# A change to a kernel

A Trainium2 kernel in raw Bass. Each change is traced through the code before it is run; then its result is given, and at the end why.

## The inputs

From the reference program:

~~~python
D_MODEL = 1024
BATCH = 1
SEQ = 2048
DEPTH = 1
CHUNK = 64
HEAD_DIM = 64
N_HEADS_A = 8
KV_A = 2
GROUP_A = N_HEADS_A // KV_A
WINDOW = 128
WINDOW_CHUNKS = WINDOW // CHUNK
N_HEADS_B = 8
Q_BLOCK = 128
WIDTH_A = N_HEADS_A * HEAD_DIM
WIDTH_B = N_HEADS_B * HEAD_DIM
MIX_WIDTH = WIDTH_A + WIDTH_B
D_FF = ((8 * D_MODEL + 3 * 256 - 1) // (3 * 256)) * 256
SPLITS = (WIDTH_A, KV_A * HEAD_DIM, KV_A * HEAD_DIM, WIDTH_B, WIDTH_B, WIDTH_B, N_HEADS_B)
IN_COLS = sum(SPLITS)
EPS = 1e-6
ATTN_SCALE = HEAD_DIM ** -0.5
NEG_INF = -1e30
kernel_name = 'hybrid_swa_sink_fox_adaln_block'
_drawn_inputs = setup_inputs
def setup_inputs(seed: int = 0) -> dict:
    key = jax.random.key(seed)
    ks = jax.random.split(key, 16)
    nrm = jax.random.normal
    D = D_MODEL
    return {
        'x': nrm(ks[0], (BATCH, SEQ, D), jnp.float32),
        'c': nrm(ks[1], (BATCH, D), jnp.float32),
        'w_ada': nrm(ks[2], (DEPTH, D, 6 * D), jnp.float32) * D ** -0.5,
        'b_ada': 0.02 * nrm(ks[3], (DEPTH, 6 * D), jnp.float32),
        'g_norm_mix': 1.0 + 0.02 * nrm(ks[4], (DEPTH, D), jnp.float32),
        'w_in': nrm(ks[5], (DEPTH, D, IN_COLS), jnp.float32) * D ** -0.5,
        'b_forget': jax.random.uniform(ks[6], (DEPTH, N_HEADS_B), jnp.float32, 1.0, 4.0),
        'sinks': 0.5 * nrm(ks[7], (DEPTH, N_HEADS_A), jnp.float32),
        'g_grp_a': 1.0 + 0.02 * nrm(ks[8], (DEPTH, WIDTH_A), jnp.float32),
        'g_grp_b': 1.0 + 0.02 * nrm(ks[9], (DEPTH, WIDTH_B), jnp.float32),
        'w_out': nrm(ks[10], (DEPTH, MIX_WIDTH, D), jnp.float32) * MIX_WIDTH ** -0.5,
        'g_norm_ffn': 1.0 + 0.02 * nrm(ks[11], (DEPTH, D), jnp.float32),
        'w_gate_up': nrm(ks[12], (DEPTH, D, 2 * D_FF), jnp.float32) * D ** -0.5,
        'w_down': nrm(ks[13], (DEPTH, D_FF, D), jnp.float32) * D_FF ** -0.5,
        'g_final': 1.0 + 0.02 * nrm(ks[14], (D,), jnp.float32),
    }
def setup_inputs(seed=0):
    import zlib
    import numpy as np
    out = dict(_drawn_inputs(seed))
    spreads = {}
    factors = {'g_norm_mix': 4.794,
     'sinks': 8.0,
     'g_grp_a': 7.115,
     'g_grp_b': 7.728,
     'g_norm_ffn': 4.846,
     'g_final': 2.917}
    for name, (base, spread) in spreads.items():
        noise = np.random.default_rng([zlib.crc32(name.encode()), seed]).standard_normal(out[name].shape)
        drawn = base * np.exp(spread * noise) if base else spread * noise
        out[name] = __import__('jax').numpy.asarray(drawn.astype(out[name].dtype))
    for name, factor in factors.items():
        out[name] = (out[name] * factor).astype(out[name].dtype)
    return out
~~~

## The kernel

This version passes the check below. Parts that the changes do not touch are left out, as marked.

~~~python
from contextlib import ExitStack
import concourse.bass as bass
from concourse import mybir
from concourse.alu_op_type import AluOpType as ALU
F32 = mybir.dt.float32
F32R = mybir.dt.float32r
ACT = mybir.ActivationFunctionType
AXX = mybir.AxisListType.X
P = 128
D = 1024
S = 2048
HD = 64
HA, KVA, HB = 8, 2, 8
GA = HA // KVA
WA, WB = HA * HD, HB * HD
DFF = 2816
EPS = 1e-6
START = 128
# ... lines 19 to 22 left out
RT = S // P
RG = 512
NRG = S // RG
TPG = RG // P
FT = DFF // P
QA0, KA0, VA0 = 0, WA, WA + KVA * HD
QB0 = VA0 + KVA * HD
KB0, VB0, FG0 = QB0 + WB, QB0 + 2 * WB, QB0 + 3 * WB
IN_COLS = FG0 + HB
PT = FG0 // P
# ... lines 33 to 35 left out
class Core:
    def __init__(self, nc, stack):
        self.nc, self.stack, self.stage_sems = nc, stack, []
# ... lines 39 to 44 left out
    def sbuf(self, name, shape, dt=F32, stack=None):
        return (stack or self.stack).enter_context(self.nc.sbuf_tensor(name, shape, dt))
    def banks(self, name, n, stack):
        return [stack.enter_context(self.nc.psum_tensor(f"{name}{i}", [P, RG], F32)) for i in range(n)]
    def sem(self, name):
        self.stage_sems.append(self.nc.alloc_semaphore(name=name))
# ... lines 51 to 66 left out
def f32(ap):
    return ap.bitcast(F32)
def stage_modulation(k, c, w_ada, vectors, ident_in, ones_in):
    nc = k.nc
    CH, SL = 12, 4
    with ExitStack() as st:
# ... lines 73 to 76 left out
        w = [k.sbuf(f"w_ada{s}", [P, DT, RG], stack=st) for s in range(SL)]
        row = k.sbuf("mod_row", [1, CH * RG], stack=st)
# ... lines 79 to 89 left out
        with nc.Block() as block:
            @block.sync
            def _(sp):
# ... lines 93 to 98 left out
                with sp.Fori(0, CH // SL) as i:
                    for s in range(SL):
                        sp.wait_ge(prod[s], START + i)
                        sp.dma_start(w[s][:, :, :], w_view[:, :, bass.ds((i * SL + s) * RG, RG)]).then_inc(w_in[s], 16)
# ... lines 103 to 107 left out
            def _(pe):
# ... lines 109 to 121 left out
                for j in range(48):
                    last = nc.tensor.matmul(small[1][:, j:j + 1], row[0:1, j * P:(j + 1) * P], k.ident[0:1, 0:1],
# ... lines 124 to 126 left out
            def _(dve):
# ... lines 128 to 131 left out
                with dve.Fori(0, CH // SL) as i:
                    for s in range(SL):
                        dve.wait_ge(prod[s], START + i + 1)
                        nc.vector.tensor_copy(row[0:1, bass.ds((i * SL + s) * RG, RG)], acc[s][0:1, :]).then_inc(row_ready[s], 1)
# ... lines 136 to 142 left out
def stage_input_norm(k, x, eps, h_hi, h_lo, stack):
    nc = k.nc
    NS = 2 * TPG
    with ExitStack() as st:
# ... lines 147 to 151 left out
        h = [k.sbuf(f"h_f32{s}", [P, RG], stack=st) for s in range(2)]
# ... lines 153 to 155 left out
        tr_done, h_ready, hi_ready, lo_ready = (k.sem("n_" + n) for n in ("t", "h", "hi", "lo"))
        x_rows = x.rearrange("o (t p) d -> (o t) p d", p=P)
        start_counts(k)
        with nc.Block() as block:
            @block.sync
            def _(sp):
                with sp.Fori(0, NRG // 2) as i:
                    for s in range(NS):
                        sp.wait_ge(tr_done, START + i * 2 * DT)
                        sp.dma_start(xs[s][:, :], x_rows[bass.ds(i * NS + s, 1), :, :].rearrange("o p d -> p (o d)"))\
                          .then_inc(x_in[s], 16)
            @block.scalar
            def _(act):
                with act.Fori(0, NRG // 2) as i:
                    for r in range(2):
# ... lines 171 to 177 left out
                        g = slice(r * TPG, (r + 1) * TPG)
# ... lines 179 to 200 left out
            def _(dve):
                with dve.Fori(0, NRG // 2) as i:
                    for r in range(2):
                        g = slice(r * TPG, (r + 1) * TPG)
# ... lines 205 to 210 left out
                        rows = bass.ds((i * 2 + r) * RG, RG)
                        for t in range(DT):
                            n = r * DT + t
                            dve.wait_ge(h_ready, START + i * 2 * DT + n + 1)
                            nc.vector.tensor_copy(h_hi[:, t, rows], h[n % 2][:, :]).then_inc(hi_ready, 1)
                            dve.wait_ge(hi_ready, START + i * 2 * DT + n + 1)
                            nc.vector.tensor_sub(h_lo[:, t, rows], h[n % 2][:, :], f32(h_hi[:, t, rows]))\
# ... lines 218 to 222 left out
def stage_projection(k, w_in, b_forget, h_hi, h_lo, proj, nf_dram):
    nc = k.nc
    with ExitStack() as st:
# ... lines 226 to 232 left out
        out = [k.sbuf(f"proj_out{s}", [P, S], stack=st) for s in range(2)]
        acc = [k.banks(f"proj_acc{s}_", NRG, st) for s in range(2)]
        logit, soft = out[0][0:HB, :], out[1][0:HB, :]
        one = k.sbuf("one_f", [HB, S], stack=st)
# ... lines 237 to 242 left out
        with nc.Block() as block:
            @block.sync
            def _(sp):
# ... lines 246 to 248 left out
                with sp.Fori(0, PT // 2) as i:
                    for s in range(2):
                        sp.wait_ge(w_lo[s], START + i)
                        sp.dma_start(raw[s][:, :, :], w_view[:, :, bass.ds((i * 2 + s) * P, P)]).then_inc(w_ld[s], 16)
            @block.tensor
            def _(pe):
                pe.wait_ge(f_split, START + 2)
                for r in range(NRG):
                    for t in range(DT):
                        a = slice(r * RG, (r + 1) * RG)
# ... lines 259 to 261 left out
                with pe.Fori(0, PT // 2) as i:
                    for s in range(2):
# ... lines 264 to 267 left out
                        for r in range(NRG):
                            a = slice(r * RG, (r + 1) * RG)
# ... lines 270 to 274 left out
            def _(act):
                act.wait_ge(f_in, START + 32)
                for r in range(NRG):
                    act.wait_ge(f_acc, START + r + 1)
                    nc.scalar.activation(logit[:, r * RG:(r + 1) * RG], acc[1][r][0:HB, :], ACT.Identity,
# ... lines 280 to 289 left out
                with act.Fori(0, PT // 2) as i:
                    for s in range(2):
                        act.wait_ge(saved[s], START + i * 16)
                        for r in range(NRG):
                            act.wait_ge(done[s], START + i * NRG + r + 1)
                            nc.scalar.activation(out[s][:, r * RG:(r + 1) * RG], acc[s][r][:, :], ACT.Copy)\
                              .then_inc(copied[s], 1)
                        act.wait_ge(copied[s], START + (i + 1) * NRG)
                        act.dma_start(proj[bass.ds((i * 2 + s) * P, P), :], out[s][:, :]).then_inc(saved[s], 16)
# ... lines 299 to 321 left out
                with dve.Fori(1, PT // 2) as i:
                    for s in range(2):
                        split(i, s)
def stage_attention_b(k, proj, nf_dram, mask_in, y):
    nc = k.nc
    NP = HB // 2
    units = [(hh, g) for hh in range(2) for g in (3, 2, 1, 0)]
    NU, UH = len(units), len(units) // 2
# ... lines 330 to 340 stand in the diff
        k_lo = [k.sbuf(f"bk_lo{s}", [P, S], F32R, stack=st) for s in range(2)]
        v_st = [k.sbuf(f"bv{s}", [P, RT, P], F32R, stack=st) for s in range(2)]
        nf = [k.sbuf(f"b_nf{s}", [P, S], stack=st) for s in range(2)]
        pf = [k.sbuf(f"b_pf{s}", [P, RT], stack=st) for s in range(2)]
        bias = [k.sbuf(f"b_bias{s}", [P, S], stack=st) for s in range(2)]
        mask = k.sbuf("b_mask", [P, P], stack=st)
        prob = [[k.sbuf(f"b_p{s}_{t}", [P, S], stack=st) for t in range(TPG)] for s in range(2)]
        mx = k.sbuf("b_mx", [P, TPG], stack=st)
        m8 = k.sbuf("b_m8", [P, 2], stack=st)
# ... lines 350 to 357 stand in the diff
        y_out = k.sbuf("b_y_out", [P, RT, 2 * HD], stack=st)
        sc = k.banks("b_sc", SB, st)
        tp = k.banks("b_tp", TB, st)
        oacc = k.banks("b_oacc", 1, st)[0]
        yt = k.banks("b_yt", 1, st)[0]
        vt = k.banks("b_vt", 1, st)[0]
        names = ("mask_in", "sc_done", "sc_used", "bias_row", "bias_ready", "mx", "neg_m", "exp", "tp_done",
                 "hi_ready", "lo_ready", "o_done", "ot_ready", "yt_done", "half", "ysum", "y_ready", "rden")
        (mask_ld, sc_done, sc_used, bias_row, bias_ready, mx_ready, neg_ready, exp_done, tp_done, hi_ready, lo_ready,
# ... lines 367 to 370 left out
        names = ("qk_in", "v_in", "qk_hi", "qk_ready", "pf", "vt_done", "v_hi", "v_lo")
        qk_ld, v_ld, qk_hi, qk_ready, pf_ready, vt_done, v_hi, v_lo = (k.sem("b_" + n) for n in names)
        def tiles_to(u):
            return K0[u + 1] if u >= 0 else K0[u + 1 + NU] - NK
        def turn(i, prepare, step, end):
            for u in range(NU):
                for m in range(n_tiles[u]):
                    step(i, u, m)
                    if u % UH == 1 and 1 <= m < 1 + PIECES:
                        hh = 1 - u // UH
                        prepare(i * 2 + (1 if hh else 2), hh, m - 1, i * NK + (0 if hh else K0[UH]),
                                i * NT + (0 if hh else UH * TPG), i + (1 if hh else 2))
            end(i)
        def share(u, m):
            if not u:
                return range(0)
            lag = 1 if n_tiles[u] == TPG else 2
            n, of = n_tiles[u - 1], n_tiles[u] - lag
            return range(max(0, m - lag) * n // of, max(0, m + 1 - lag) * n // of)
        start_counts(k)
        with nc.Block() as block:
# ... lines 392 to 402 stand in the diff
                    sp.dma_start(nf[hh][:, :], nf_dram[bass.ds(h, 1), :].to_broadcast([P, S])).then_inc(nf_ld[hh], 16)
                sp.dma_start(mask[:, :], mask_in).then_inc(mask_ld, 16)
                load(0, 0, 0, 0)
                with sp.Fori(0, NP) as i:
                    load(i * 2 + 1, i * 2 + 1, 1, i * NT)
                    load((i * 2 + 2) % HB, i * 2 + 2, 0, i * NT + UH * TPG)
            @block.gpsimd
            def _(pool):
                pool.wait_ge(mask_ld, START + 16)
                with pool.Fori(0, NP) as i:
                    for u, (hh, g) in enumerate(units):
                        if u % UH == 0:
                            pool.wait_ge(nf_ld[hh], START + (i + 1) * 16)
                            pool.wait_ge(pf_ready, START + i * 2 + hh + 1)
                        for t in range(TPG):
                            n, q = u * TPG + t, g * TPG + t
                            ub, tb = (n - 2) // TPG, (n - 2) % TPG
                            c = tiles_to(ub - 1) + (tb + 1) * (units[ub][1] + 1)
                            wait_apart(pool, passed[0], sc_used, START + i * NK + c)
                            b = bias[n % 2]
                            nc.gpsimd.tensor_scalar(b[:, 0:(q + 1) * P], nf[hh][:, 0:(q + 1) * P], 1.0, pf[hh][:, q:q + 1],
                                                    ALU.mult, ALU.add).then_inc(bias_row, 1)
                            pool.wait_ge(bias_row, START + i * NT + n + 1)
                            nc.gpsimd.tensor_tensor(b[:, q * P:(q + 1) * P], b[:, q * P:(q + 1) * P], mask[:, :], ALU.add)\
                              .then_inc(bias_ready, 1)
# ... lines 428 to 434 stand in the diff
                    wait_apart(pe, passed[2], v_lo, START + m * 2 + b)
                    for j in range(8):
                        last = nc.tensor.transpose(vt[:, j * HD:(j + 1) * HD], v_in[:, (b * 8 + j) * P:(b * 8 + j + 1) * P],
                                                   k.ident[0:HD, 0:HD])
                    last.then_inc(vt_done, 1)
                def scores(i, u, m):
                    hh, g = units[u]
                    t, c = m // (g + 1), m % (g + 1)
                    q, n = g * TPG + t, K0[u] + m
                    if u % UH == 0 and m == 0:
                        pe.wait_ge(qk_ready, START + i * 4 + hh * 2 + 2)
                    w = RG if c < g else (t + 1) * P
                    pe.wait_ge(sc_used, START + i * NK + (n - SB + 1 if n >= SB else 0))
                    a, b = slice(q * P, (q + 1) * P), slice(c * RG, c * RG + w)
                    nc.tensor.matmul(sc[n % SB][:, 0:w], q_st[hh][:, a], k_hi[hh][:, b], start=True, stop=False)
                    nc.tensor.matmul(sc[n % SB][:, 0:w], q_st[hh][:, a], k_lo[hh][:, b], start=False, stop=True)\
                      .then_inc(sc_done, 1)
                def transposes(i, u, j):
                    g, n = units[u][1], K0[u] + j
                    if j == 0:
                        pe.wait_ge(exp_done, START + i * NT + (u + 1) * TPG)
                    pe.wait_ge(lo_ready, START + i * NK + n - TB + 1)
                    for t in range(max(0, j - g * TPG), TPG):
                        last = nc.tensor.transpose(tp[n % TB][:, t * P:(t + 1) * P],
                                                   prob[u % 2][t][:, j * P:(j + 1) * P], k.ident[:, :])
                    last.then_inc(tp_done, 1)
                def products(i, u, j):
                    hh, g = units[u]
                    n = K0[u] + j
                    c0 = max(0, j - g * TPG) * P
                    if j == 0:
                        pe.wait_ge(ot_ready, START + i * NU + u)
# ... lines 467 to 474 stand in the diff
                    pe.wait_ge(sum_ready, START + i * NU + u)
# ... lines 476 to 496 stand in the diff
                with pe.Fori(0, NP) as i:
                    turn(i, prepare, step, end)
# ... lines 499 to 505 stand in the diff
                    act.wait_ge(o_done, START + tiles)
                    nc.scalar.activation(v_st[hh][:, b * 8:(b + 1) * 8, 0:HD],
                                         vt[:, :].rearrange("p (j d) -> p j d", d=HD), ACT.Copy).then_inc(v_hi, 1)
                def exps(i, n):
                    u, t = n // TPG, n % TPG
                    w = (units[u][1] * TPG + t + 1) * P
                    if t == 0:
                        act.wait_ge(rden_ready, START + i * NU + u - 1)
                    act.wait_ge(neg_ready, START + i * NT + n + 1)
                    nc.scalar.activation(prob[u % 2][t][:, 0:w], prob[u % 2][t][:, 0:w], ACT.Exp,
                                         bias=neg_m[:, n % 2:n % 2 + 1], scale=SCALE,
                                         accum_out=den[:, u % 2, t:t + 1]).then_inc(exp_done, 1)
                def part(i, u, js):
                    g = units[u][1]
                    for j in js:
                        n = K0[u] + j
# ... lines 522 to 528 stand in the diff
                    nc.scalar.activation(ot[:, :], oacc[:, :], ACT.Copy).then_inc(ot_ready, 1)
                def finish(i, u):
                    act.wait_ge(yt_done, START + i * NU + u + 1)
                    act.wait_ge(sum_ready, START + i * NU + u)
                    nc.scalar.activation(y_half[:, :, :], yt[:, :].rearrange("p (t c) -> p t c", c=P)[:, :, HD:P],
# ... lines 534 to 551 stand in the diff
                    act.dma_start(y[:, bass.ds(WA + i * P, P)].rearrange("(t p) c -> p t c", p=P), y_out[:, :, :])\
                       .then_inc(y_saved, 16)
                for piece in range(PIECES):
                    prepare(0, 0, piece, 0, 0, 1)
                with act.Fori(0, NP) as i:
                    turn(i, prepare, step, end)
                act.wait_ge(y_saved, START + NP * 16)
# ... lines 559 to 577 stand in the diff
                                                -1.0, None, ALU.mult).then_inc(pf_ready, 1)
                    if b >= 0:
                        dve.wait_ge(v_hi, START + m * 2 + b + 1)
                        v = v_st[hh][:, b * 8:(b + 1) * 8, :]
                        nc.vector.tensor_sub(v[:, :, HD:P], vt[:, :].rearrange("p (j d) -> p j d", d=HD),
                                             f32(v[:, :, 0:HD])).then_inc(v_lo, 1)
                def logits(i, u, m):
                    g = units[u][1]
                    t, c = m // (g + 1), m % (g + 1)
                    n, x = u * TPG + t, K0[u] + m
                    if c == 0:
                        dve.wait_ge(bias_ready, START + i * NT + n + 1)
                    if m == 0:
                        dve.wait_ge(tp_done, START + i * NK + tiles_to(u - 2))
                    w = RG if c < g else (t + 1) * P
                    cols = slice(c * RG, c * RG + w)
                    wait_apart(dve, passed[1], sc_done, START + i * NK + x + 1)
                    nc.vector.tensor_tensor_reduce(out=prob[u % 2][t][:, cols], in0=sc[x % SB][:, 0:w],
                                                   in1=bias[n % 2][:, cols], scale=1.0, scalar=INV_SCALE * NEG,
                                                   op0=ALU.add, op1=ALU.max, accum_out=mx[:, c:c + 1]).then_inc(sc_used, 1)
                    if c == g:
                        dve.wait_ge(sc_used, START + i * NK + x + 1)
                        nc.vector.reduce_max(m8[:, n % 2:n % 2 + 1], mx[:, 0:g + 1], AXX).then_inc(mx_ready, 1)
                        dve.wait_ge(mx_ready, START + i * NT + n + 1)
                        dve.wait_ge(exp_done, START + i * NT + n - 1)
                        nc.vector.tensor_scalar(neg_m[:, n % 2:n % 2 + 1], m8[:, n % 2:n % 2 + 1], -SCALE, None,
                                                ALU.mult).then_inc(neg_ready, 1)
                def part(i, u, js):
                    g = units[u][1]
                    for j in js:
# ... lines 608 to 614 stand in the diff
                    dve.wait_ge(y_ready, START + i * NU + u)
                    nc.vector.reciprocal(rden[:, :], den[:, u % 2, :]).then_inc(rden_ready, 1)
                def finish(i, u):
                    hh, g = units[u]
                    dve.wait_ge(half_ready, START + i * NU + u + 1)
                    nc.vector.tensor_add(y_sum[:, :, :], yt[:, :].rearrange("p (t c) -> p t c", c=P)[:, :, 0:HD],
                                         y_half[:, :, :]).then_inc(sum_ready, 1)
                    dve.wait_ge(sum_ready, START + i * NU + u + 1)
                    dve.wait_ge(rden_ready, START + i * NU + u + 1)
                    if u == 0:
                        dve.wait_ge(y_saved, START + i * 16)
# ... lines 626 to 643 stand in the diff
                with dve.Fori(0, NP) as i:
                    turn(i, prepare, step, end)
def stage_attention_a(k, proj, band_in, sinks, y):
    nc = k.nc
    with ExitStack() as st:
        q_in = k.sbuf("aq_in", [P, GA, S], stack=st)
        q_st = k.sbuf("aq", [P, GA, S], F32R, stack=st)
        k_in = k.sbuf("ak_in", [P, S], stack=st)
        k_hi = k.sbuf("ak_hi", [P, S], F32R, stack=st)
        k_lo = k.sbuf("ak_lo", [P, S], F32R, stack=st)
        v_in = k.sbuf("av_in", [HD, S], stack=st)
        v_st = k.sbuf("av", [P, RT, P], F32R, stack=st)
# ... lines 656 to 666 left out
        pt_hi = [k.sbuf(f"a_pt_hi{s}", [P, RG], F32R, stack=st) for s in range(2)]
        pt_lo = [k.sbuf(f"a_pt_lo{s}", [P, RG], F32R, stack=st) for s in range(2)]
        ot = k.sbuf("a_ot", [P, RG], stack=st)
# ... lines 670 to 673 left out
        tp = k.banks("a_tp", 2, st)
        oacc = k.banks("a_oacc", 1, st)[0]
        yt = k.banks("a_yt", 1, st)[0]
        vt = k.banks("a_vt", 2, st)
        qk_ld, v_ld, band_ld, qk_hi, qk_ready = (k.sem("a_" + n) for n in ("qk_in", "v_in", "band_in", "qk_hi", "qk_ready"))
        vt_done, v_hi, v_lo, zeroed = (k.sem("a_" + n) for n in ("vt_done", "v_hi", "v_lo", "zeroed"))
        names = ("sc_done", "logits", "mx", "m", "neg_m", "exp", "sink_e", "den", "rden", "tp_done",
                 "hi_ready", "lo_ready", "o_done", "ot_ready", "yt_done", "half", "ysum", "y_ready")
        (sc_done, logits, mx_ready, m_ready, neg_ready, exp_done, sink_done, den_ready, rden_ready, tp_done,
         hi_ready, lo_ready, o_done, ot_ready, yt_done, half_ready, sum_ready, y_ready) = (k.sem("a_" + n) for n in names)
# ... lines 684 to 689 left out
        with nc.Block() as block:
            @block.sync
            def _(sp):
                with sp.Fori(0, KVA) as i:
                    sp.wait_ge(qk_ready, START + i * 2)
                    for half in range(2):
                        rows = slice(half * HD, (half + 1) * HD)
                        sp.dma_start(k_in[rows, :], proj[bass.ds(KA0 + i * HD, HD), :]).then_inc(qk_ld, 16)
                        sp.dma_start(q_in[rows, :, :], proj[bass.ds(QA0 + i * GA * HD, GA * HD), :]
                                     .rearrange("(g d) s -> d g s", d=HD)).then_inc(qk_ld, 16)
                    sp.wait_ge(vt_done, START + i * 2)
                    sp.dma_start(v_in[:, :], proj[bass.ds(VA0 + i * HD, HD), :]).then_inc(v_ld, 16)
                    sp.wait_ge(logits, START + i * RT)
                    sp.wait_ge(sink_done, START + i * RT)
                    sp.dma_start(band[:, :, :], band_in[bass.ds(i, 1), :, :, :].rearrange("o p g c -> p (o g) c"))\
                      .then_inc(band_ld, 16)
                    sp.dma_start(sink[:, :], sinks[:, bass.ds(i * GA, GA)].to_broadcast([P, GA])).then_inc(band_ld, 16)
            @block.tensor
            def _(pe):
                with pe.Fori(0, KVA) as i:
# ... lines 710 to 716 left out
                    pe.wait_ge(qk_ready, START + i * 2 + 2)
                    def scores(j):
                        pe.wait_ge(logits, START + i * RT + j)
                        c0 = HD if j else P
                        keys = slice((j - 1) * P + c0, (j + 1) * P)
                        for g in range(GA):
                            q = q_st[:, g, j * P:(j + 1) * P]
                            nc.tensor.matmul(sc[0][:, g, c0:], q, k_hi[:, keys], start=True, stop=False)
                            last = nc.tensor.matmul(sc[0][:, g, c0:], q, k_lo[:, keys], start=False, stop=True)
                        last.then_inc(sc_done, 1)
                    def products(j):
                        pe.wait_ge(exp_done, START + i * RT + j + 1)
                        pe.wait_ge(zeroed, START + 2)
                        mine = [(n, a) for n, (x, a) in enumerate(tiles) if x == j]
                        for n, a in mine:
                            pe.wait_ge(lo_ready, START + i * NK + (n - 1 if n >= 2 else 0))
                            for g in range(GA):
                                last = nc.tensor.transpose(tp[n % 2][:, g * P:(g + 1) * P],
                                                           prob[j % 2][:, g, a * P:(a + 1) * P], k.ident[:, :])
                            last.then_inc(tp_done, 1)
                        for n, a in mine:
                            if n == mine[0][0]:
                                pe.wait_ge(ot_ready, START + i * RT + j)
                            pe.wait_ge(lo_ready, START + i * NK + n + 1)
                            v = v_st[:, j - 1 + a, :]
                            nc.tensor.matmul(oacc[:, :], v, pt_hi[n % 2][:, :], start=(n == mine[0][0]), stop=False)
                            nc.tensor.matmul(oacc[:, :], v, pt_lo[n % 2][:, :], start=False, stop=(n == mine[-1][0]))\
                              .then_inc(o_done, 1)
                        pe.wait_ge(ot_ready, START + i * RT + j + 1)
                        pe.wait_ge(sum_ready, START + i * RT + j)
                        for g in range(GA):
                            last = nc.tensor.transpose(yt[:, g * P:(g + 1) * P], ot[:, g * P:(g + 1) * P], k.ident[:, :])
                        last.then_inc(yt_done, 1)
                    pe.wait_ge(v_lo, START + i * 2 + 2)
                    scores(0)
                    for j in range(RT):
                        if j + 1 < RT:
                            scores(j + 1)
                        products(j)
            @block.scalar
            def _(act):
                with act.Fori(0, KVA) as i:
                    for b in range(2):
                        act.wait_ge(vt_done, START + i * 2 + b + 1)
                        act.wait_ge(o_done, START + i * NK)
                        nc.scalar.activation(v_st[:, b * 8:(b + 1) * 8, 0:HD],
                                             vt[b][:, :].rearrange("p (j d) -> p j d", d=HD), ACT.Copy).then_inc(v_hi, 1)
                    def exps(j):
                        act.wait_ge(neg_ready, START + i * RT + j + 1)
                        c0 = HD if j else P
                        for g in range(GA):
                            p = prob[j % 2][:, g, c0:]
                            last = nc.scalar.activation(p, p, ACT.Exp, bias=neg_m[:, j % 2, g:g + 1],
                                                        accum_out=den[:, j % 2, g:g + 1])
                        last.then_inc(exp_done, 1)
                        nc.scalar.activation(sink_e[:, j % 2, :], sink_m[:, j % 2, :], ACT.Exp).then_inc(sink_done, 1)
                    def copies(j):
                        mine = [n for n, (x, _) in enumerate(tiles) if x == j]
                        for n in mine:
                            act.wait_ge(tp_done, START + i * NK + n + 1)
                            act.wait_ge(o_done, START + i * NK + (n - 1 if n >= 2 else 0))
                            nc.scalar.activation(pt_hi[n % 2][:, :], tp[n % 2][:, :], ACT.Copy).then_inc(hi_ready, 1)
                        act.wait_ge(o_done, START + i * NK + mine[-1] + 1)
                        act.wait_ge(yt_done, START + i * RT + j)
                        nc.scalar.activation(ot[:, :], oacc[:, :], ACT.Copy).then_inc(ot_ready, 1)
                        act.wait_ge(yt_done, START + i * RT + j + 1)
                        act.wait_ge(sum_ready, START + i * RT + j)
                        nc.scalar.activation(y_half[:, :, :], yt[:, :].rearrange("p (t c) -> p t c", c=P)[:, :, HD:P],
                                             ACT.Copy).then_inc(half_ready, 1)
                        act.wait_ge(y_ready, START + i * RT + j + 1)
                        act.dma_start(y[j * P:(j + 1) * P, bass.ds(i * GA * HD, GA * HD)],
                                      y_out[j % 2][:, :, :].rearrange("p g d -> p (g d)")).then_inc(y_saved[j % 2], 16)
                    exps(0)
                    for j in range(RT):
                        if j + 1 < RT:
                            exps(j + 1)
# ... lines 793 to 796 left out
            def _(dve):
                for s in range(2):
                    nc.vector.memset(prob[s][:, :, 0:HD], 0.0).then_inc(zeroed, 1)
                with dve.Fori(0, KVA) as i:
                    dve.wait_ge(qk_ld, START + (i + 1) * 64)
                    dve.wait_ge(sc_done, START + i * RT)
                    nc.vector.tensor_copy(k_hi[:, :], k_in[:, :]).then_inc(qk_hi, 1)
                    nc.vector.tensor_copy(q_st[:, :, :], q_in[:, :, :]).then_inc(qk_hi, 1)
                    dve.wait_ge(qk_hi, START + i * 2 + 2)
                    nc.vector.tensor_sub(k_lo[:, :], k_in[:, :], f32(k_hi[:, :])).then_inc(qk_ready, 1)
                    nc.vector.tensor_sub(q_st[HD:P, :, :], q_in[HD:P, :, :], f32(q_st[HD:P, :, :])).then_inc(qk_ready, 1)
                    for b in range(2):
                        dve.wait_ge(v_hi, START + i * 2 + b + 1)
                        v = v_st[:, b * 8:(b + 1) * 8, :]
                        nc.vector.tensor_sub(v[:, :, HD:P], vt[b][:, :].rearrange("p (j d) -> p j d", d=HD),
                                             f32(v[:, :, 0:HD])).then_inc(v_lo, 1)
                    def maxima(j):
                        s = j % 2
                        c0 = HD if j else P
# ... lines 816 to 820 left out
                        nc.vector.scalar_tensor_tensor(prob[s][:, :, c0:], sc[0][:, :, c0:], SCALE, band[:, :, c0 - HD:],
                                                       ALU.mult, ALU.add).then_inc(logits, 1)
                        dve.wait_ge(logits, START + n)
                        nc.vector.reduce_max(mx[:, s, :], prob[s][:, :, c0:], AXX).then_inc(mx_ready, 1)
# ... lines 825 to 830 left out
                    def outputs(j):
# ... lines 832 to 838 left out
                        for x in [x for x, (u, _) in enumerate(tiles) if u == j]:
                            dve.wait_ge(hi_ready, START + i * NK + x + 1)
                            nc.vector.tensor_sub(pt_lo[x % 2][:, :], tp[x % 2][:, :], f32(pt_hi[x % 2][:, :])).then_inc(lo_ready, 1)
# ... lines 842 to 855 left out
def stage_output(k, y, x, w_out, w_gate_up, w_down, eps, out):
# ... lines 857 to 859 left out
    with ExitStack() as st:
# ... lines 861 to 864 left out
        act_hi = k.sbuf("act_hi", [P, FT, RG], F32R, stack=st)
        act_lo = k.sbuf("act_lo", [P, FT, RG], F32R, stack=st)
        h_hi = k.sbuf("g_hi", [P, DT, RG], F32R, stack=st)
        h_lo = k.sbuf("g_lo", [P, DT, RG], F32R, stack=st)
        xt = k.sbuf("xt", [P, DT, RG], stack=st)
        assert nc.sbuf_base >= act_at + 2 * FT * RG * 4 and act_at % 32 == 0
        rows = nc.alloc_sbuf_tensor_at("rows", [P, 2 * TPG + 1, D], F32, offset=act_at)
        y_row = [rows[:, t, :] for t in range(TPG)]
        x_row = [rows[:, TPG + t, :] for t in range(TPG)]
        o_row = y_row
        junk = rows[:, 2 * TPG, :]
        tmp = [k.sbuf(f"o_tmp{s}", [P, RG], stack=st) for s in range(2)]
        sq_hi = k.sbuf("sq_hi", [P, RG], F32R, stack=st)
        sq_lo = k.sbuf("sq_lo", [P, RG], F32R, stack=st)
        rms = k.sbuf("o_rms", [P, RG], stack=st)
        rstd = k.sbuf("o_rstd", [P, RG], stack=st)
# ... lines 881 to 900 left out
        one = lambda v, n: v[bass.ds(n, 1), :, :].rearrange("o p d -> p (o d)")
        start_counts(k)
        with nc.Block() as block:
            @block.sync
            def _(sp):
# ... lines 906 to 909 left out
                with sp.Fori(0, NRG) as r:
                    with sp.Fori(0, N_OUT // NSLOT) as a:
                        for s in range(NSLOT):
                            load((s, r * PER + a), raw[s][:, :, :], wo_v[:, :, bass.ds((a * NSLOT + s) * P, P)])
                    with sp.Fori(0, FT // 2) as a:
                        for s in range(NSLOT):
                            col = (a * 2 + s // 2) * P + (s % 2) * DFF
                            load((s, r * PER + a + N_OUT // NSLOT), raw[s][:, :, :], wg_v[:, :, bass.ds(col, P)])
                    with sp.Fori(0, DT // 4) as a:
                        for n in range(12):
                            t0, nt = DOWN[n % 3]
                            load((n % NSLOT, r * PER + (N_OUT + N_UP) // NSLOT + a * 3 + n // NSLOT),
                                 raw[n % NSLOT][:, 0:nt, :], wd_v[:, t0:t0 + nt, bass.ds((a * 4 + n // 3) * P, P)])
            @block.tensor
            def _(pe):
# ... lines 925 to 931 left out
                def sums(r, half):
                    for t in range(DT):
                        n = half * DT + t
# ... lines 935 to 938 left out
                with pe.Fori(0, NRG) as r:
# ... lines 940 to 974 left out
                    for n in range(2 * TPG):
                        q, half = n // 2, n % 2
                        pe.wait_ge(S_["o_ready"], START + r * (2 * TPG) + (n - 3 if n >= 4 else 0))
                        for t in range(4):
                            last = nc.tensor.transpose(bank[n % 4][:, t * P:(t + 1) * P],
                                                       xt[:, half * 4 + t, q * P:(q + 1) * P], k.ident[:, :])
                        last.then_inc(S_["fin_t"], 1)
            @block.scalar
            def _(act):
                def squares(r, half):
                    for t in range(DT):
                        n = half * DT + t
                        act.wait_ge(S_["final" if half else "resid"], START + r * DT + t + 1)
                        act.wait_ge(S_["sq_lo"], START + r * (2 * DT) + (n - 1 if n >= 2 else 0))
                        nc.scalar.activation(tmp[t % 2][:, :], xt[:, t, :], ACT.Square).then_inc(S_["sq"], 1)
                    act.wait_ge(S_["sum"], START + r * (2 * DT) + (half + 1) * DT)
                    nc.scalar.activation(rms[:, :], bank[7][:, :], ACT.Sqrt, bias=eps[:, 0:1], scale=1.0 / D)\
                      .then_inc(S_["rms"], 1)
                with act.Fori(0, NRG) as r:
# ... lines 994 to 1008 left out
                    for n in range(2 * DT):
                        t = n % DT
                        act.wait_ge(S_["tr"], START + r * (2 * DT) + n + 1)
                        if n < DT:
                            act.wait_ge(S_["h_lo"], START + r * (2 * DT) + (n - 1 if n >= 2 else 0))
                            nc.scalar.activation(tmp[n % 2][:, :], bank[n % 4][:, :], ACT.Copy,
                                                 scale=k.cols[:, V_GGRP + t:V_GGRP + t + 1]).then_inc(S_["tr_copied"], 1)
                        else:
                            nc.scalar.activation(xt[:, t, :], bank[n % 4][:, :], ACT.Copy).then_inc(S_["tr_copied"], 1)
# ... lines 1018 to 1029 left out
                    for n in range(2 * TPG):
                        q, half = n // 2, n % 2
                        act.wait_ge(S_["fin_t"], START + r * (2 * TPG) + n + 1)
                        nc.scalar.activation(o_row[q][:, half * RG:(half + 1) * RG], bank[n % 4][:, :], ACT.Copy)\
                          .then_inc(S_["o_ready"], 1)
                        if half:
# ... lines 1036 to 1039 left out
            def _(dve):
# ... lines 1041 to 1047 left out
                def square_parts(r, half):
                    for t in range(DT):
                        n = half * DT + t
# ... lines 1051 to 1055 left out
                    dve.wait_ge(S_["rms"], START + r * 2 + half + 1)
                    nc.vector.reciprocal(rstd[:, :], rms[:, :]).then_inc(S_["rstd"], 1)
                    dve.wait_ge(S_["rstd"], START + r * 2 + half + 1)
# ... lines 1059 to 1062 left out
                with dve.Fori(0, NRG) as r:
# ... lines 1064 to 1066 left out
                    for t in range(TPG):
                        for a in range(2):
                            c = slice(a * WA, (a + 1) * WA)
# ... lines 1070 to 1091 left out
                    def gated(a, n):
# ... lines 1093 to 1098 left out
                        nc.vector.tensor_copy(act_hi[:, bass.ds(ft, 1), :].rearrange("p o n -> p (o n)"), tmp[n][:, :])\
                          .then_inc(S_["act_hi"], 1)
                        dve.wait_ge(S_["act_hi"], START + f + 1)
                        nc.vector.tensor_sub(act_lo[:, bass.ds(ft, 1), :].rearrange("p o n -> p (o n)"), tmp[n][:, :],
                                             f32(act_hi[:, bass.ds(ft, 1), :].rearrange("p o n -> p (o n)")))\
# ... lines 1104 to 1113 left out
                    def finish(a, t):
                        dve.wait_ge(w_used[(3 * t + 2) % NSLOT], START + r * PER + DN0 + a * 3 + (3 * t + 2) // NSLOT + 1)
                        col = bass.ds(a * 4 + t, 1)
                        nc.vector.scalar_tensor_tensor(xt[:, col, :].rearrange("p o n -> p (o n)"), bank[4 + t % 2][:, :],
                                                       k.mod[:, bass.ds(a * 4 + t + 5 * DT, 1)],
# ... lines 1119 to 1131 left out
def build(nc, x, c, w_ada, b_ada, g_norm_mix, w_in, b_forget, sinks, g_grp_a, g_grp_b, w_out, g_norm_ffn,
          w_gate_up, w_down, g_final, ident, ones, mask, band, out):
    proj = nc.dram_tensor("proj_t", (PT * P, S), F32, kind="Internal").ap()
    nf = nc.dram_tensor("neg_f8", (HB, S), F32, kind="Internal").ap()
    y = nc.dram_tensor("y_heads", (S, WA + WB), F32, kind="Internal").ap()
# ... lines 1137 to 1140 left out
    with ExitStack() as stack:
# ... lines 1142 to 1151 left out
        with ExitStack() as st:
            h_hi = k.sbuf("h_hi", [P, DT, S], F32R, stack=st)
            h_lo = k.sbuf("h_lo", [P, DT, S], F32R, stack=st)
            stage_input_norm(k, x, eps, h_hi, h_lo, st)
            k.end_stage()
            stage_projection(k, w_in, b_forget, h_hi, h_lo, proj, nf)
            k.end_stage()
        stage_attention_b(k, proj, nf, mask, y)
        k.end_stage()
        stage_attention_a(k, proj, band, sinks, y)
# ... lines 1162 to 1177 left out
def kernel(**inputs):
# ... lines 1179 to 1183 left out
    for name, a in [(n, np.ascontiguousarray(inputs[n])) for n in _INS] + list(_constants().items()):
        arrays[f"in_{name}"] = a
        args.append(nc.dram_tensor(f"in_{name}", a.shape, mybir.dt.from_np(a.dtype), kind="ExternalInput").ap())
    args.append(nc.dram_tensor("out", (1, S, D), F32, kind="ExternalOutput").ap())
# ... lines 1188 to 1190 left out
~~~

## The check

Each version is built for the chip and then run in the instruction-level simulator with its race detector on. The run must end, and the outputs must be finite and agree with the reference within bounds. A version can fail by a data race, a semaphore race, a deadlock, NaN or inf, wrong values, a read of memory that it has not written, or a refusal by the build. The simulator fills memory that was never written with NaN and refuses most reads of bytes that still belong to an earlier tile. The race detector takes semaphore waits and drains, with what follows from them, as order. Queue order serves between TensorE's matmuls and transposes, except in the row-tile case below; on another engine it does not order a compute instruction's write after an earlier compute instruction's read, whatever the distance. It also counts as data races, when nothing orders them, two engines on one PSUM bank and 32-partition quadrant, reads included; two matmuls from different row tiles of one tiling mode into one bank and quadrant; and two Pool instructions in which different Q7 cores both read or both write the same 16 partitions, the cores being counted from each operand's start partition. A wait on an engine's compute instruction covers its earlier compute instructions. Most reads of SBUF or PSUM bytes last written under another tensor's name are refused, padding included.

## Change 1, to the kernel above

~~~diff
--- before.py
+++ after.py
@@ -330,11 +330,10 @@
     n_tiles = [TPG * (g + 1) for _, g in units]
     K0 = [sum(n_tiles[:u]) for u in range(NU + 1)]
     NK, NT = K0[-1], NU * TPG
-    SB, TB = 3, 2
+    SB, TB = 2, 3
     PIECES = 6
     with ExitStack() as st:
-        q_in = k.sbuf("bq_in", [P, S], stack=st)
-        k_in = k.sbuf("bk_in", [P, S], stack=st)
+        qk_in = k.sbuf("bqk_in", [P, S], stack=st)
         v_in = k.sbuf("bv_in", [HD, S], stack=st)
         q_st = [k.sbuf(f"bq{s}", [P, S], F32R, stack=st) for s in range(2)]
         k_hi = [k.sbuf(f"bk_hi{s}", [P, S], F32R, stack=st) for s in range(2)]
@@ -350,8 +349,8 @@
         neg_m = k.sbuf("b_neg_m", [P, 2], stack=st)
         den = k.sbuf("b_den", [P, 2, TPG], stack=st)
         rden = k.sbuf("b_rden", [P, TPG], stack=st)
-        pt_hi = [k.sbuf(f"b_pt_hi{s}", [P, RG], F32R, stack=st) for s in range(2)]
-        pt_lo = [k.sbuf(f"b_pt_lo{s}", [P, RG], F32R, stack=st) for s in range(2)]
+        pt_hi = [k.sbuf(f"b_pt_hi{s}", [P, RG], F32R, stack=st) for s in range(TB)]
+        pt_lo = [k.sbuf(f"b_pt_lo{s}", [P, RG], F32R, stack=st) for s in range(TB)]
         ot = k.sbuf("b_ot", [P, RG], stack=st)
         y_half = k.sbuf("b_y_half", [P, TPG, HD], stack=st)
         y_sum = k.sbuf("b_y_sum", [P, TPG, HD], stack=st)
@@ -392,11 +391,11 @@
             @block.sync
             def _(sp):
                 def load(h, m, hh, biases):
-                    sp.wait_ge(qk_ready, START + m * 2)
-                    for half in range(2):
-                        rows = slice(half * HD, (half + 1) * HD)
-                        sp.dma_start(q_in[rows, :], proj[bass.ds(QB0 + h * HD, HD), :]).then_inc(qk_ld, 16)
-                        sp.dma_start(k_in[rows, :], proj[bass.ds(KB0 + h * HD, HD), :]).then_inc(qk_ld, 16)
+                    for n, row in enumerate((KB0, QB0)):
+                        sp.wait_ge(qk_ready, START + m * 2 + n)
+                        for half in range(2):
+                            sp.dma_start(qk_in[half * HD:(half + 1) * HD, :], proj[bass.ds(row + h * HD, HD), :])\
+                              .then_inc(qk_ld, 16)
                     sp.wait_ge(vt_done, START + m * 2)
                     sp.dma_start(v_in[:, :], proj[bass.ds(VB0 + h * HD, HD), :]).then_inc(v_ld, 16)
                     sp.wait_ge(bias_ready, START + biases)
@@ -428,7 +427,7 @@
             @block.tensor
             def _(pe):
                 def prepare(m, hh, piece, tiles, biases, loads):
-                    b = piece - (PIECES - 2)
+                    b = piece - 2 if piece in (2, 3) else -1
                     if b < 0:
                         return
                     pe.wait_ge(v_ld, START + (m + 1) * 16)
@@ -467,8 +466,8 @@
                         if u % UH == 0:
                             pe.wait_ge(v_lo, START + i * 4 + hh * 2 + 2)
                     pe.wait_ge(lo_ready, START + i * NK + n + 1)
-                    nc.tensor.matmul(oacc[:, c0:RG], v_st[hh][:, j, :], pt_hi[n % 2][:, c0:RG], start=(j == 0), stop=False)
-                    nc.tensor.matmul(oacc[:, c0:RG], v_st[hh][:, j, :], pt_lo[n % 2][:, c0:RG],
+                    nc.tensor.matmul(oacc[:, c0:RG], v_st[hh][:, j, :], pt_hi[n % TB][:, c0:RG], start=(j == 0), stop=False)
+                    nc.tensor.matmul(oacc[:, c0:RG], v_st[hh][:, j, :], pt_lo[n % TB][:, c0:RG],
                                      start=False, stop=(j == n_tiles[u] - 1)).then_inc(o_done, 1)
                 def finish(i, u):
                     pe.wait_ge(ot_ready, START + i * NU + u + 1)
@@ -476,21 +475,25 @@
                     for t in range(TPG):
                         last = nc.tensor.transpose(yt[:, t * P:(t + 1) * P], ot[:, t * P:(t + 1) * P], k.ident[:, :])
                     last.then_inc(yt_done, 1)
+                waiting = []
                 def part(i, u, js):
                     for j in js:
                         transposes(i, u, j)
-                        if j:
-                            products(i, u, j - 1)
-                        if j == n_tiles[u] - 1:
-                            products(i, u, j)
+                        waiting.append((u, j))
+                        if len(waiting) > 2:
+                            products(i, *waiting.pop(0))
+                    if not js and waiting:
+                        products(i, *waiting.pop(0))
                 def step(i, u, m):
                     scores(i, u, m)
-                    if m == 0 and u >= 2:
+                    if m == 3 and u >= 2:
                         finish(i, u - 2)
                     part(i, u - 1, share(u, m))
                 def end(i):
+                    part(i, NU - 1, range(n_tiles[NU - 1]))
+                    while waiting:
+                        part(i, NU - 1, ())
                     finish(i, NU - 2)
-                    part(i, NU - 1, range(n_tiles[NU - 1]))
                     finish(i, NU - 1)
                 for piece in range(PIECES):
                     prepare(0, 0, piece, 0, 0, 1)
@@ -499,7 +502,7 @@
             @block.scalar
             def _(act):
                 def prepare(m, hh, piece, tiles, biases, loads):
-                    b = piece - (PIECES - 2)
+                    b = piece - 2 if piece in (2, 3) else -1
                     if b < 0:
                         return
                     act.wait_ge(vt_done, START + m * 2 + b + 1)
@@ -522,7 +525,7 @@
                         c0 = max(0, j - g * TPG) * P
                         act.wait_ge(tp_done, START + i * NK + n + 1)
                         act.wait_ge(o_done, START + i * NK + n - 1)
-                        nc.scalar.activation(pt_hi[n % 2][:, c0:RG], tp[n % TB][:, c0:RG], ACT.Copy).then_inc(hi_ready, 1)
+                        nc.scalar.activation(pt_hi[n % TB][:, c0:RG], tp[n % TB][:, c0:RG], ACT.Copy).then_inc(hi_ready, 1)
                 def copy_out(i, u):
                     act.wait_ge(o_done, START + i * NK + K0[u + 1])
                     act.wait_ge(yt_done, START + i * NU + u)
@@ -534,18 +537,19 @@
                                          ACT.Copy).then_inc(half_ready, 1)
                 def step(i, u, m):
                     t, c = m // (units[u][1] + 1), m % (units[u][1] + 1)
-                    if m == 0 and u >= 2:
-                        copy_out(i, u - 2)
                     if c == 0 and (u or t):
                         exps(i, u * TPG + t - 1)
+                    if m == 2 and u >= 2:
+                        copy_out(i, u - 2)
                     part(i, u - 1, share(u, m))
-                    if m == 0 and u >= 2:
+                    if m == 3 and u >= 2:
                         finish(i, u - 2)
                 def end(i):
+                    exps(i, NT - 1)
+                    part(i, NU - 1, range(2))
                     copy_out(i, NU - 2)
-                    exps(i, NT - 1)
+                    part(i, NU - 1, range(2, n_tiles[NU - 1]))
                     finish(i, NU - 2)
-                    part(i, NU - 1, range(n_tiles[NU - 1]))
                     copy_out(i, NU - 1)
                     finish(i, NU - 1)
                     act.wait_ge(y_ready, START + (i + 1) * NU)
@@ -559,19 +563,20 @@
             @block.vector
             def _(dve):
                 def prepare(m, hh, piece, tiles, biases, loads):
-                    b = piece - (PIECES - 2)
+                    b = piece - 2 if piece in (2, 3) else -1
                     if piece == 0:
-                        dve.wait_ge(qk_ld, START + (m + 1) * 64)
+                        dve.wait_ge(qk_ld, START + m * 64 + 32)
                         dve.wait_ge(sc_done, START + tiles)
-                        nc.vector.tensor_copy(k_hi[hh][:, :], k_in[:, :]).then_inc(qk_hi, 1)
+                        nc.vector.tensor_copy(k_hi[hh][:, :], qk_in[:, :]).then_inc(qk_hi, 1)
                     if piece == 1:
-                        nc.vector.tensor_copy(q_st[hh][:, :], q_in[:, :]).then_inc(qk_hi, 1)
-                    if piece == 2:
                         dve.wait_ge(qk_hi, START + m * 2 + 1)
-                        nc.vector.tensor_sub(k_lo[hh][:, :], k_in[:, :], f32(k_hi[hh][:, :])).then_inc(qk_ready, 1)
-                    if piece == 3:
+                        nc.vector.tensor_sub(k_lo[hh][:, :], qk_in[:, :], f32(k_hi[hh][:, :])).then_inc(qk_ready, 1)
+                    if piece == 4:
+                        dve.wait_ge(qk_ld, START + m * 64 + 64)
+                        nc.vector.tensor_copy(q_st[hh][:, :], qk_in[:, :]).then_inc(qk_hi, 1)
+                    if piece == 5:
                         dve.wait_ge(qk_hi, START + m * 2 + 2)
-                        nc.vector.tensor_sub(q_st[hh][HD:P, :], q_in[HD:P, :], f32(q_st[hh][HD:P, :])).then_inc(qk_ready, 1)
+                        nc.vector.tensor_sub(q_st[hh][HD:P, :], qk_in[HD:P, :], f32(q_st[hh][HD:P, :])).then_inc(qk_ready, 1)
                         dve.wait_ge(nf_ld[hh], START + loads * 16)
                         dve.wait_ge(bias_ready, START + biases)
                         nc.vector.tensor_scalar(pf[hh][:, :], nf[hh][:, :].rearrange("p (t c) -> p t c", c=P)[:, :, 0],
@@ -608,7 +613,7 @@
                         n = K0[u] + j
                         c0 = max(0, j - g * TPG) * P
                         dve.wait_ge(hi_ready, START + i * NK + n + 1)
-                        nc.vector.tensor_sub(pt_lo[n % 2][:, c0:RG], tp[n % TB][:, c0:RG], f32(pt_hi[n % 2][:, c0:RG]))\
+                        nc.vector.tensor_sub(pt_lo[n % TB][:, c0:RG], tp[n % TB][:, c0:RG], f32(pt_hi[n % TB][:, c0:RG]))\
                           .then_inc(lo_ready, 1)
                 def inverse(i, u):
                     dve.wait_ge(exp_done, START + i * NT + (u + 1) * TPG)
@@ -626,18 +631,25 @@
                     nc.vector.tensor_tensor(y_out[:, g * TPG:(g + 1) * TPG, hh * HD:(hh + 1) * HD], y_sum[:, :, :],
                                             rden[:, :].unsqueeze(2).to_broadcast([P, TPG, HD]), ALU.mult)\
                       .then_inc(y_ready, 1)
+                waiting = []
                 def step(i, u, m):
                     if m == 0 and u >= 2:
                         inverse(i, u - 2)
                     logits(i, u, m)
-                    part(i, u - 1, share(u, m))
-                    if m == 1 and u >= 2:
+                    js = share(u, m)
+                    while waiting:
+                        part(i, *waiting.pop(0))
+                    part(i, u - 1, js[:-1])
+                    waiting.append((u - 1, js[-1:]))
+                    if m == 3 and u >= 2:
                         finish(i, u - 2)
                 def end(i):
                     inverse(i, NU - 2)
+                    while waiting:
+                        part(i, *waiting.pop(0))
+                    part(i, NU - 1, range(n_tiles[NU - 1]))
                     finish(i, NU - 2)
                     inverse(i, NU - 1)
-                    part(i, NU - 1, range(n_tiles[NU - 1]))
                     finish(i, NU - 1)
                 for piece in range(PIECES):
                     prepare(0, 0, piece, 0, 0, 1)
~~~

### Trace

1. Hunks in order.
 - `SB, TB = 2, 3`: banks 2+3+1+1+1 = 8, as before. `q_in` and `k_in` merge into `qk_in`.
 - `pt_hi`, `pt_lo`: three slots each.
 - `load`: K rows, then Q rows, each behind its own `qk_ready` wait; `qk_ld`.
 - PE, ACT and DVE `prepare`: V pieces move to 2 and 3. DVE order is K copy, K sub, V, V, Q copy, Q sub with `pf`.
 - `products`, ACT `part`, DVE `part`: index `n % TB`.
 - PE `part`: products lag two tiles through `waiting`. `finish` moves to m == 3; `end` is reordered.
 - ACT `step`/`end`: exps first, `copy_out` at m == 2, `finish` at m == 3.
 - DVE `step`/`end`: last tile of each share deferred one step, `finish` at m == 3.

2. Constants. n_tiles = 16,12,8,4,16,12,8,4; K0 = 0,16,28,36,40,56,68,76,80; NK = 80, NT = 32, NU = 8. SBUF per partition loses 8192 bytes and gains 2 × 2048, so it shrinks by 4096.

3. `sc` with two banks. `scores` waits `sc_used` for n-1 when n >= 2, so the logits of tile n-2 are done. For n = 0 and 1 it waits i*80, all of the last iteration. Since 80 % 2 = 0, slots alternate cleanly over the back edge.

4. `tp` with three banks: 80 % 3 = 2, so does the slot ring break at the back edge? Tile 78 uses slot 0 and so does the next tile 0. The wait for n = 0 is `lo_ready` >= i*80-2, which covers only tile 77. However, PE in `end` drains every product, and `products` for tile 79 waits `lo_ready` >= i*80+80 (old i). PE passes that before the next body, so slots 0 and 1 are free. In the body, n waits for the lo of n-3, which follows ACT's read by `hi_ready`.

5. `pt_hi`/`pt_lo` over the same edge. ACT waits `o_done` >= i*80+n-1. For n = 0 that covers tile 78, the last user of slot 0; for n = 1 it covers 79, slot 1; n = 2 takes slot 2, last used by 77. `pt_lo` is written after `hi_ready`, hence after the same `o_done`. The ACT overwrite against DVE's earlier read of `pt_hi` is ordered because the product itself waited for `lo_ready`.

6. Does that `o_done` wait, stricter than three slots need, deadlock with the lag? ACT's hi of n needs product n-2. PE issues transposes n, appends, and pops n-2 once three wait. Transposes n need lo n-3; product n-2 needs lo n-2. DVE defers only the last tile n of a step, and the previous step's deferred tile runs after this step's `logits`, whose scores PE issues at the step's start. No cycle there.

7. Unit changes, u = 2: shares are empty at m = 0, 1, so `if not js and waiting` pops (0,14), then (0,15). Lo of 15 was deferred from u=1, m=11 and is done in u=2, m=0 after logits. ACT at m = 2 does `copy_out(0)`, `o_done` >= 16, met. At m = 3 PE runs `finish(0)` with `ot_ready` 1, then transposes (1,2) and product (1,0), also behind `ot_ready` 1.

8. u = 3, lag 1: shares are empty, 0-1, 2-4, 5-7. m = 0 pops (1,10). m = 1 transposes (2,0), (2,1), then pops (1,11). ACT's hi of n = 29 wants `o_done` 28, exactly that product. `copy_out(1)` at m = 2 needs 28, and precedes ACT's part. PE's product (2,0) at m = 2 waits `ot_ready` 2, provided by it. At m = 3 DVE has lo 4, 5, 6 done, with 7 deferred, then waits `half_ready`. ACT's tile 7 needs product 5, whose lo is done, so ACT reaches `finish`.

9. u = 4, where 4 tiles spread over 16 steps: tiles 0,1,2,3 fall at m = 5, 8, 12, 15. Empty steps pop (2,6), (2,7) at m = 0, 1. The pop of (3,0) is at m = 6. It needs a lo that DVE does after `logits` m = 6, and PE's scores for 6 are already issued. (3,3) is popped at u=5, m=0 in the same way. The hi of n = 40 needs product 38, popped at m = 13.

10. `end`: `waiting` holds (6,6), (6,7). Transposes (7,0), (7,1) pop them. ACT: exps(31), hi of 76 needs product 74, hi of 77 needs 75, `copy_out(6)` needs 76 counts, then tiles 78, 79. Product (7,0) waits `ot_ready` 7, supplied between. DVE does the deferred (6,7), four tiles, then `finish(6)`. PE drains, and `finish(6)` gives `yt_done`; `copy_out(7)` and `finish(7)` follow through `sum_ready` 7. `inverse(7)` waits `y_ready` 7. The Python lists end empty (DVE's only after its drain), so the traced body is consistent for each trip.

11. `oacc`: tile (u,0) starts with c0 = 0 over the full bank and waits `ot_ready` i*8+u, so ACT's read of the previous unit has ended. No second group opens in that bank. `yt` is rewritten only after `sum_ready`, after both readers.

12. Is `qk_in` overwritten too soon? The first trip waits `qk_ready` START+0, K lands, `qk_ld` = 32. DVE waits m*64+32, copies `k_hi`, then subtracts into `k_lo`, `qk_ready` = 1. Only then are the Q DMAs issued, so the 32 cannot be reached by Q increments. This respects the Trainium skill's DMA page, where only the full increments mean landed data. The Q copy waits 64; the Q sub raises `qk_ready` to 2, which gates the next K. A wait on the sub covers the earlier copy. PE's `qk_ready` +2 covers both parts.

13. Can the new load order lock V? PE at m = 3 waits `v_ld`. SP reaches V after `qk_ready` m*2+1, from DVE piece 1 at m = 2, before any V wait. Piece 4 waits for Q, issued before V. No cycle. The single `vt` bank is kept by PE's `v_lo` waits of m*2 and m*2+1; `wait_apart`'s body is left out.

14. Earlier V writes: at u=5, m=3 ACT writes `v_st[0]` after `o_done` i*80+40; (3,3) was popped at m = 0. At u = 1 it writes `v_st[1]` after `o_done` i*80, already drained. `q_st[hh]` in piece 4 follows DVE's own `sc_done` wait from piece 0. `pf` in piece 5 keeps its `nf_ld` and `bias_ready` waits, and is read by Pool only after `pf_ready`.

15. `prob`, `den`, `neg_m`. `logits` at m = 0 still waits for the transposes of u-2, all issued by the end of unit u-1. Exps of unit u wait for `inverse(u-2)`, still at m = 0. `neg_m` row n needs exp n-2, which ACT runs a row earlier, before that step's `copy_out`.

16. Weighing: no fault was found. The riskiest access is the slot-0 reuse over the back edge with 80 % 3 = 2. It is closed for `tp` by `pe.wait_ge(lo_ready, START + i * NK + n + 1)` in the drained products, and for `pt_hi` by `act.wait_ge(o_done, START + i * NK + n - 1)`. The forecast is that the version will pass; what remains open is only the unprinted `wait_apart`.

Verdict before the run: it passes the check (chance of passing: 90 in 100).

### Result

The version passed the check.

## Why change 1 passed

A near version deadlocked:

~~~text
DeadlockException: Deadlock detected!
simulate(): machine quiescent with 10 timeline(s) still parked — deadlock:
  Core 0: PE waits for DVE, DVE waits for PE.
  The program has branches, so an instruction said to be still to come may never run.
  Core 0: PE is stuck at I-2601 (Matmult, kernel.py:469): b_lo_ready (Sem110) is 158 and must be >= 159. DVE I-4144 (TensorTensor, kernel.py:616) adds 1 on each pass of its loop, and DVE is stuck in that loop at I-4426; 79 more instructions would add to it.
[cut]
~~~

From that version to this one:

~~~diff
--- before.py
+++ after.py
@@ -637,7 +637,9 @@
                         inverse(i, u - 2)
                     logits(i, u, m)
+                    js = share(u, m)
                     while waiting:
                         part(i, *waiting.pop(0))
-                    waiting.append((u - 1, share(u, m)))
+                    part(i, u - 1, js[:-1])
+                    waiting.append((u - 1, js[-1:]))
                     if m == 3 and u >= 2:
                         finish(i, u - 2)
~~~

The tightest place is the split of each step's tiles between PE and DVE. In a step that transposes tiles, PE pops a product only when `len(waiting) > 2`, so there it needs `lo_ready` up to two tiles behind its newest transpose. DVE may therefore leave the step's last tile until after the next `logits`, but not a tile that lies two behind it. `part(i, u - 1, js[:-1])` followed by `waiting.append((u - 1, js[-1:]))` stays within that limit.

The near version deferred the whole share. In unit 3 the shares are empty, 0-1, 2-4 and 5-7. At m = 2 PE transposes (2,4) and pops (2,2), tile 28 + 2 = 30, whose wait is 128 + 31 = 159. DVE had finished only tiles 28 and 29, giving 128 + 30 = 158, and had put off 2-4. Its next action was the `logits` of m = 3, which waits on `sc_done` for scores that PE issues only after this product. The message gives exactly 158 against 159 at a `products` matmul. It does not name DVE's wait, which is likely `sc_done`.

In the passing version DVE runs tiles 2 and 3 at m = 2 and defers only 4, which PE first needs at m = 3, after issuing those scores. The deciding rule comes from the code: engines run their streams in order, and a deferred tile must not be needed before the next scores.

On a chip. No chip run of this version is shown, and a pass in the simulator leaves that open.

The trace in hindsight. The forecast was right. Step 6 decided it: DVE defers only a step's last tile, which runs after `logits` whose scores PE issues first, while PE's products lag two. Step 8 walked unit 3, where the near version stuck, but did not test the pop of (2,2) at m = 2, the critical one. Step 16 ranked the slot-0 reuse as riskiest, while the near run shows the deferral was the tighter place.

The step left resting on unprinted lines is 13, for the body of `wait_apart`. The pass settles that doubt for the simulator's check only.

To carry over. When one engine's work is deferred past its next cross-engine wait, take the step with the largest share and compare the newest tile the other engine needs inside that step with the last tile finished before the wait. A lag of two leaves room to defer one tile here, not a share of three.
